# A change to a kernel

A Trainium2 kernel in Tile. Each change is traced through the code before it is run; then its result is given, and at the end why.

## The inputs

From the reference program:

~~~python
D_MODEL = 2048
BATCH = 1
SEQ = 256
DEPTH = 1
NSA_HEADS = 8
NSA_GROUPS = 2
NSA_HPG = NSA_HEADS // NSA_GROUPS
NSA_HD = 128
CMP_LEN = 32
CMP_STRIDE = 16
CMP_HID = 256
SLC_LEN = 64
SLC_TOPK = 16
WINDOW = 512
Q_BLOCK = 128
ML_HEADS = 4
ML_DQK = 128
ML_DV = 256
ML_CHUNK = 64
ML_CONV = 4
D_FF = 5632
FFN_CONV = 3
ALPHA = (2 * DEPTH) ** 0.25
BETA = (8 * DEPTH) ** -0.25
LN_EPS = 1e-5
NEG_INF = -1e30
IN_SIZES = (NSA_HEADS * NSA_HD, 3 * 2 * NSA_GROUPS * NSA_HD, 3 * NSA_HEADS,
            2 * ML_HEADS * ML_DQK, ML_HEADS * ML_DV, 2 * ML_HEADS, ML_HEADS * ML_DV, 2 * D_MODEL)
IN_COLS = (NSA_HEADS * NSA_HD + 3 * 2 * NSA_GROUPS * NSA_HD + 3 * NSA_HEADS
           + 2 * ML_HEADS * ML_DQK + ML_HEADS * ML_DV + 2 * ML_HEADS + ML_HEADS * ML_DV + 2 * D_MODEL)
kernel_name = "nsa_mlstm_convffn_hybrid"
_drawn_inputs = setup_inputs
def setup_inputs(seed: int = 0) -> dict:
    key = jax.random.key(seed)
    ks = jax.random.split(key, 24)
    def nrm(k, shape, scale):
        return jax.random.normal(k, shape, jnp.float32) * scale
    d = D_MODEL
    ml_qk_w = 2 * ML_HEADS * ML_DQK
    f_bias = jnp.linspace(3.0, 6.0, ML_HEADS)[None, :] + nrm(ks[9], (DEPTH, ML_HEADS), 0.1)
    i_bias = nrm(ks[10], (DEPTH, ML_HEADS), 0.1)
    return {
        "x": nrm(ks[0], (BATCH, SEQ, d), 1.0),
        "c": nrm(ks[1], (BATCH, d), 1.0),
        "w_ada": nrm(ks[2], (DEPTH, d, 6 * d), d ** -0.5),
        "b_ada": nrm(ks[3], (DEPTH, 6 * d), 0.01),
        "w_in": nrm(ks[4], (DEPTH, d, IN_COLS), d ** -0.5),
        "cmp_pe": nrm(ks[5], (DEPTH, 2, CMP_LEN, NSA_HD), 0.02),
        "cmp_w1": nrm(ks[6], (DEPTH, 2, CMP_LEN * NSA_HD, CMP_HID), (CMP_LEN * NSA_HD) ** -0.5),
        "cmp_w2": nrm(ks[7], (DEPTH, 2, CMP_HID, NSA_HD), CMP_HID ** -0.5),
        "ml_conv_w": nrm(ks[8], (DEPTH, ML_CONV, ml_qk_w), ML_CONV ** -0.5),
        "ml_conv_b": nrm(ks[11], (DEPTH, ml_qk_w), 0.01),
        "ml_gate_b": jnp.concatenate([i_bias, f_bias], axis=-1),
        "ml_norm_g": 1.0 + nrm(ks[12], (DEPTH, ML_HEADS * ML_DV), 0.02),
        "w_br_nsa": nrm(ks[13], (DEPTH, NSA_HEADS * NSA_HD, d), (NSA_HEADS * NSA_HD) ** -0.5),
        "w_br_ml": nrm(ks[14], (DEPTH, ML_HEADS * ML_DV, d), (ML_HEADS * ML_DV) ** -0.5),
        "w_o": nrm(ks[15], (DEPTH, d, d), BETA * d ** -0.5),
        "w_up": nrm(ks[16], (DEPTH, d, 2 * D_FF), d ** -0.5),
        "ffn_conv_w": nrm(ks[17], (DEPTH, FFN_CONV, D_FF), FFN_CONV ** -0.5),
        "ffn_conv_b": nrm(ks[18], (DEPTH, D_FF), 0.01),
        "w_down": nrm(ks[19], (DEPTH, D_FF, d), BETA * D_FF ** -0.5),
        "ln_g": 1.0 + nrm(ks[20], (DEPTH, 2, d), 0.02),
        "ln_b": nrm(ks[21], (DEPTH, 2, d), 0.01),
    }
def setup_inputs(seed=0):
    import zlib
    import numpy as np
    out = dict(_drawn_inputs(seed))
    spreads = {}
    factors = {'b_ada': 6.782,
     'cmp_pe': 198.59,
     'ml_conv_b': 23.334,
     'ml_norm_g': 92.963,
     'ffn_conv_b': 22.893,
     'ln_b': 3.865}
    for name, (base, spread) in spreads.items():
        noise = np.random.default_rng([zlib.crc32(name.encode()), seed]).standard_normal(out[name].shape)
        drawn = base * np.exp(spread * noise) if base else spread * noise
        out[name] = __import__('jax').numpy.asarray(drawn.astype(out[name].dtype))
    for name, factor in factors.items():
        out[name] = (out[name] * factor).astype(out[name].dtype)
    return out
~~~

## The kernel

This version passes the check below. Parts that the changes do not touch are left out, as marked.

~~~python
from contextlib import ExitStack
import concourse.bass as bass
import concourse.tile as tile
from concourse import mybir
from concourse._compat import with_exitstack
F32 = mybir.dt.float32
F32R = mybir.dt.float32r
AF = mybir.ActivationFunctionType
ALU = mybir.AluOpType
AX = mybir.AxisListType
PSUM = bass.MemoryType.PSUM
P = 128
S = 256
D = 2048
KD = D // P
H, G, HPG, HD = 8, 2, 4, 128
NCMP = 15
CMP_LEN, CMP_STRIDE = 32, 16
MH, MDV = 4, 256
DFF = 5632
KF = DFF // P
ALPHA = 2 ** 0.25
EPS = 1e-5
NEG = -1e30
SCALE = HD ** -0.5
NBLK = 24
NDOWN = 4 * 11
NEV = 100
GROUPS = (3, 6, 7)
STEPS = (((0, 1), (2, 3), (4,), (5,)), ((0, 1), (2, 3), (4, 5), (6,)))
PACE = ((28, 0.51), (54, 0.3), (96, 0.55))
FIRST = 2
HELD = 4
GR1, GR2 = 1.0, 0.5
UR = 0.5
NT2 = 8
RATES = (1.0, 0.75, 0.55)
WB = (7, 4, 4)
NU0, NU1 = 4, 1
NREST = 46
NIDLE = 12, 6
OFFB, OFFA, OFFN = (16, 48), 48, 64
MORD = (0, 2, 1, 3)
PTV = 2
YA = 2
ACOLS = 2596
AW = 392
A_MO, A_G, A_IF, A_V, A_MV = 0, 1024, 1048, 1056, 1568
(R_CW, R_CB, R_PE, R_NG, C_U, C_CADD, C_C01, C_SEL, C_ONE, R_N) = (
    0, 32, 40, 104, 112, 240, 272, 304, 336, 344)
R_ID, R_C, R_BADA, R_HEAD = 0, 128, 144, 240
R_FB, R_FN = 3 * KF, 4 * KF
class Chunks(list):
    def __getitem__(self, i):
        return list.__getitem__(self, i[1])
def order_b(gi):
    kn = GROUPS[gi]
    held, free = range(2 * HELD), range(2 * HELD, 2 * HELD + 8)
    if gi:
        parts = [(ks, g) for ks in STEPS[gi - 1] for g in ((free, held) if ks[-1] == kn - 1 and gi == 1 else (held, free))]
    else:
        parts = [([k], g) for ks in ((0, 1), (2,)) for g in (free, held) for k in ks]
    return [(b, ks) for ks, g in parts for b in g] + [(b, range(kn)) for b in range(16, NBLK)]
@with_exitstack
def build(ctx: ExitStack, tc: tile.TileContext, d, out, dbg=None):
    nc = tc.nc
    dbg = dbg or {}
    def dump(name, ap):
        if name in dbg:
            nc.sync.dma_start(dbg[name], ap)
    p0 = ctx.enter_context(tc.tile_pool(name="p0", bufs=1))
    wp = ctx.enter_context(tc.tile_pool(name="wp", bufs=1))
    psm = ctx.enter_context(tc.tile_pool(name="psm", bufs=4, space=PSUM))
    psa = ctx.enter_context(tc.tile_pool(name="psa", bufs=4, space=PSUM))
    head = p0.tile([P, R_HEAD], F32, name="head")
    prm = cst = p0.tile([P, R_N], F32, name="prm")
    nc.sync.dma_start(head, d["head"])
    epsc = p0.tile([P, 1], F32, name="epsc")
    nc.vector.memset(epsc, EPS)
    modc = p0.tile([P, 6, KD], F32, name="modc")
    parts = p0.tile([P, 2, KD, 2], F32, name="parts")
    st0 = p0.tile([P, 4, 6], F32, name="st_0", tag="st", bufs=2)
    xt = p0.tile([P, 2, D], F32, name="xt", tag="t16")
# ... lines 84 to 87 left out
    def mm(o, lhsT, rhs, start, stop):
        nc.tensor.matmul(o, lhsT, rhs, start=start, stop=stop)
    def t2(shape, name, dt=F32):
        return p0.tile(shape, dt, name=name, tag="t2", bufs=NT2)
    def bank(pool, name, dt=F32):
        return pool.tile([P, 512], dt, name=name, tag="b")
    def load(src, after=None):
        n = src.shape[-1]
        t = wp.tile([P, 1024], F32, name="w", tag="w", bufs=WB[0])
        ins = nc.sync.dma_start(t[:, :n], src)
        if after:
            behind(ins, after)
        return t
    lows, xlows, fresh, moved = [], [], [], []
    def behind(ins, other):
        tc.add_manual_dep(ins.ins, other.ins.name, mybir.DependencyInfo(
            mybir.DependencyClass.NoSync, mybir.DependencyReason.DATA), reason="order")
    def halves(off):
        return [wp.tile([P, 1024 + OFFN], F32R, name=nm, tag=nm, bufs=b)[:, off:off + 1024]
                for nm, b in (("wh", WB[1]), ("wl", WB[2]))]
    def load_split(src, off=0, t=None, after=None):
        n = src.shape[-1]
        if t is None:
            t = load(src)
        wh, wl = halves(off)
        hi = nc.scalar.copy(wh[:, :n], t[:, :n])
        while moved:
            behind(moved.pop(0)(), hi)
        lows.append(nc.vector.tensor_sub(wl[:, :n], t[:, :n], wh[:, :n]))
        if after:
            behind(lows[-1], after)
        if fresh:
            fresh[1] -= 1
            if fresh[1] < 0:
                behind(hi, fresh[0])
                fresh.clear()
        return wh, wl
    def split_into(t, hi, lo):
        nc.scalar.copy(hi, t)
        nc.vector.tensor_sub(lo, t, hi)
    def mm_b(ps, wh, wl, i, xt, k, start, stop):
        a, b = wh[:, i * P:(i + 1) * P], wl[:, i * P:(i + 1) * P]
        mm(ps, a, xt[:, k, 0, :], start, False)
        mm(ps, a, xt[:, k, 1, :], False, False)
        mm(ps, b, xt[:, k, 0, :], False, stop)
    def mm_a(ps, xt, k, t, wh, wl, start, stop):
        xh, xl = xt[:, k, 0, t * P:(t + 1) * P], xt[:, k, 1, t * P:(t + 1) * P]
        mm(ps, xh, wh, start, False)
        mm(ps, xh, wl, False, False)
        mm(ps, xl, wh, False, stop)
    def rstd_steps(var, out_ap, n, nm, after=None):
        t = p0.tile([P, 3, 8], F32, name="rs_" + nm, tag="rs", bufs=4)
# ... lines 140 to 155 left out
    def rstd(var, out_ap, n, nm, after=None):
        for _ in rstd_steps(var, out_ap, n, nm, after):
            pass
# ... lines 159 to 164 left out
    crow = p0.tile([P, D], F32, name="crow")
# ... lines 166 to 173 left out
    def ada_chunk(m, k):
        if ring and ring[0] is None:
            ring.pop(0)
        elif ring:
# ... lines 178 to 181 left out
            wide.append(nc.sync.dma_start(t.rearrange("p (i n) -> p i n", i=2),
                                          d["w_ada"][r:r + 2].rearrange("i p n -> p i n")))
            def products():
                ins = nc.vector.scalar_tensor_tensor(t, t, 1.0, crow, op0=ALU.mult, op1=ALU.mult,
                                                     accum_out=parts[:, row(m), k, 0:1])
                for order in (lows, summed):
                    if order:
                        behind(ins, order[-1])
                while xlows:
                    behind(xlows.pop(0)(), ins)
            yield products, True
            return
        for i in range(2):
            t = load(d["w_ada"][(m * KD + k) * 2 + i])
            def products(t=t, i=i):
                ins = nc.vector.scalar_tensor_tensor(
                    t, t, 1.0, crow[:, i * 1024:(i + 1) * 1024], op0=ALU.mult, op1=ALU.mult,
                    accum_out=parts[:, row(m), k, i:i + 1])
                if lows:
                    behind(ins, lows[-1])
            yield products, i == 1
    def ada_cols(m, n, k0, k1, then=None):
# ... lines 204 to 209 left out
        def last():
            products()
            o, v = modc[:, m:m + n, k0:k1], parts[:, row(m):row(m) + n, k0:k1, :]
            if not one:
                nc.vector.tensor_add(o, v[:, :, :, 0], v[:, :, :, 1])
            summed.append(nc.vector.tensor_add(o, v[:, :, :, 0] if one else o, bada[:, m:m + n, k0:k1]))
            if then:
                then()
        yield last
    def ada_rows(m, dst, c):
        yield from ada_cols(m, 1, 8 * c, 8 * c + 8)
        for _ in range(YA):
            yield
        for i in range(2):
            k = 8 * c + 4 * i
            ps = bank(psa, "ps_adar")
            for j in range(4):
                nc.tensor.transpose(ps[:, j * P:(j + 1) * P],
                                    modc[:, m, k + j:k + j + 1].to_broadcast([P, P]), ident)
            nc.scalar.copy(dst[:, k * P:(k + 4) * P], ps)
        yield
    def run_all(g):
        for f in g:
            if f:
                f()
    class Ticker:
        def __init__(self):
            self.q, self.credit, self.late = [], 0.0, []
        def add(self, g, front=False):
            self.q.insert(min(1, len(self.q)) if front else len(self.q), g)
        def flush(self):
            late, self.late = self.late, []
            for f in late:
                f()
        def tick(self, n):
            self.flush()
            self.credit = self.credit + n if self.q else 0.0
            while self.credit >= 1 and self.q:
                self.credit -= 1
                try:
                    f = next(self.q[0])
                    if f:
                        self.late.append(f)
                except StopIteration:
                    self.q.pop(0)
                    self.credit += 1
        def force(self):
            self.flush()
            f = next(self.q[0], 1)
            if f == 1:
                self.q.pop(0)
            elif f:
                f()
        def drain(self):
            self.flush()
            while self.q:
                run_all(self.q.pop(0))
            self.credit = 0.0
    tk = Ticker()
    gst = ExitStack()
    pg = gst.enter_context(tc.tile_pool(name="pg", bufs=1))
    def big(name, offset=0):
        t = p0.tile([P, 2 * KD * S + OFFN], F32R, name=name, tag="hT")[:, offset:offset + 2 * KD * S]
        return t.rearrange("p (k a b) -> p k a b", k=KD, a=2)
    hT = big("hT")
    nT = pg.tile([P, KD, S], F32, name="nT", tag="u16")
    def ln_stats(src, nm):
        st = p0.tile([P, 4, 6], F32, name="st_" + nm, tag="st", bufs=2)
        for c in range(4):
            nc.vector.bn_stats(st[:, c, :], src[:, c * 512:(c + 1) * 512])
        return ln_aggr(st, nm)
    def nmr(mv):
        nc.vector.tensor_scalar(mv[:, 1:2], mv[:, 0:1], mv[:, 2:3], -1.0, op0=ALU.mult, op1=ALU.mult)
    def ln_start(st, nm):
        mv = p0.tile([P, 3], F32, name="mv_" + nm, tag="mv", bufs=4)
        nc.vector.bn_aggr(mv[:, 0:2], st)
        steps = rstd_steps(mv[:, 1:2], mv[:, 2:3], 1, nm)
        next(steps)
        return mv, steps
    def ln_aggr(st, nm):
        mv, steps = ln_start(st, nm)
        for _ in steps:
            pass
        return mv
    mvx = []
    def normalise(t, c):
        v = xt[:, t, c * 512:(c + 1) * 512]
        nc.scalar.activation(v, v, AF.Identity, bias=mvx[t][:, 1:2], scale=mvx[t][:, 2:3])
    psx = {}
    def turn(p, t):
        if p not in psx:
            psx[p] = bank(psa, "ps_nT")
        for i in range(2):
            k = 2 * p + i
            nc.tensor.transpose(psx[p][:, (2 * i + t) * P:(2 * i + t + 1) * P],
                                xt[:, t, k * P:(k + 1) * P], ident)
    def turned(p):
        if p == 0:
            return nc.scalar.copy(nT[:, 1, :], psx.pop(p)[:, S:])
        return nc.scalar.copy(nT[:, 2 * p:2 * p + 2, :], psx.pop(p).rearrange("p (a b) -> p a b", a=2))
    psb = {}
    def idle(n, w, z):
        ps = bank(psm, "ps_i")
        for i in range(n):
            tc.keep_in_program_order(nc.tensor.matmul(ps, w, z, start=True, stop=True))
    def modulate_in(k0, k1):
        tmp = t2([P, 2, S], "hm")[:, :k1 - k0, :]
        for k in range(k0, k1):
            nc.scalar.activation(tmp[:, k - k0, :], nT[:, k, :], AF.Identity,
                                 bias=modc[:, 0, k:k + 1], scale=modc[:, 1, k:k + 1])
        fresh[:] = [nc.scalar.copy(hT[:, k0:k1, 0, :], tmp), 2]
        xlows.append(lambda: nc.vector.tensor_sub(hT[:, k0:k1, 1, :], tmp, hT[:, k0:k1, 0, :]))
    def modulate_one(k, src):
        tmp = t2([P, S], "hm1")
        for o in (hT[:, k, 0, :], tmp):
            nc.scalar.activation(o, src, AF.Identity, bias=modc[:, 0, k:k + 1], scale=modc[:, 1, k:k + 1])
        return lambda: nc.vector.tensor_sub(hT[:, k, 1, :], tmp, hT[:, k, 0, :])
    ready = [FIRST]
    def ada_mod(k0, k1):
        while k0 < k1:
            k = min(k0 + 2, k1)
            yield from ada_cols(0, 2, k0, k, lambda k0=k0, k=k: (modulate_in(k0, k), ready.append(k)))
            k0 = k
    adaA = pg.tile([P, 2, D], F32, name="adaA", tag="gates0")
    adas = [adaA[:, i, :] for i in range(2)]
    ast = ExitStack()
    pa = ast.enter_context(tc.tile_pool(name="pa", bufs=1))
    accQ = pa.tile([P, H, S], F32, name="accQ")
    accM = pa.tile([P, 8, S], F32, name="accM", tag="m8")
# ... lines 339 to 343 left out
    def one_mod(k, low=lambda f: f()):
        yield from ada_cols(0, 2, k, k + 1, lambda: (low(modulate_one(k, nT[:, k, :])), ready.append(k + 1)))
    first, second, third = ada_cols(0, 2, 0, 1), one_mod(1, later.append), one_mod(2, later.append)
    splits = [halves(OFFB[i % 2]) for i in range(4)]
    begun = [None] * 5
    for j in range(HELD, HELD + 4):
        psb[j] = bank(psm, "ps_b")
    def high(n):
        nc.scalar.copy(splits[n][0], begun[n])
    def low(n):
        lows.append(nc.vector.tensor_sub(splits[n][1], begun[n], splits[n][0]))
    def opened(n, k, b0, w, x, end=False):
        for i in range(8):
            b = b0 + i
            mm(psb[b // 2][:, (b % 2) * S:(b % 2 + 1) * S], splits[n][w][:, i * P:(i + 1) * P], hT[:, k, x, :],
               not (k or w or x or b % 2), end and b % 2 == 1)
    idle(NIDLE[0], zr[:, :P], zr)
    with tc.manual_schedule(engines={mybir.EngineType.DVE, mybir.EngineType.Activation, mybir.EngineType.PE}):
# ... lines 362 to 367 left out
        todo = [next(first) for _ in range(2)]
        begun[0] = load(d["w_in_b"][0])
        sums = [next(second) for _ in range(2)]
        for n in range(1, 4):
            begun[n] = load(d["w_in_b"][n])
        sums += [next(third) for _ in range(2)]
        begun[4] = load(d["w_in_b"][4], wide[-1])
        steps = []
        for t in range(2):
            st = p0.tile([P, 4, 6], F32, name="st_x%d" % t, tag="st", bufs=2)
# ... lines 378 to 385 left out
            mv, g = ln_start(st, "x%d" % t)
            mvx.append(mv)
            steps.append(g)
        normalise(0, 3)
        high(0)
# ... lines 391 to 434 left out
        high(3)
        splits.append(halves(OFFB[0]))
        high(4)
        low(2)
# ... lines 439 to 447 left out
        low(4)
        lows.append(later[1]())
        opened(4, 2, 8, 1, 0)
        opened(4, 2, 8, 0, 1, True)
    identr = pa.tile([P, P], F32R, name="identr")
    maskr = pa.tile([P, P], F32R, name="maskr")
    nc.vector.tensor_copy(identr, ident)
    accC = pa.tile([P, 4, S], F32, name="accC", tag="c4")
    KT = pa.tile([P, G, 2, 2, P], F32, name="KT")
    MV1 = MDV + 1
    projA = pa.tile([P, 2, ACOLS], F32, name="projA")
    mv1 = projA[:, :, A_MV:].rearrange("p t (h v) -> p t h v", v=MV1)
    nc.vector.memset(mv1[:, :, :, MDV:], 1.0)
    def conv():
        for b in range(8):
            cw = lambda j: prm[:, R_CW + 4 * b + j:R_CW + 4 * b + j + 1]
            y = t2([P, S], "cvt")
            nc.scalar.activation(y, accM[:, b, :], AF.Identity, bias=prm[:, R_CB + b:R_CB + b + 1],
                                 scale=cw(3))
            for j in (2, 1, 0):
                sh = 3 - j
                nc.vector.scalar_tensor_tensor(y[:, sh:], accM[:, b, :S - sh], cw(j), y[:, sh:],
                                               op0=ALU.mult, op1=ALU.add)
            nc.scalar.activation(accM[:, b, :], y, AF.Silu)
    kcT = pa.tile([P, 2, 32], F32, name="kcT")
    nc.gpsimd.memset(kcT, 0.0)
    vcm = pa.tile([48, 2, P], F32R, name="vcm")
    selr = pa.tile([36, 4], F32R, name="selr")
    def compress():
# ... lines 477 to 479 left out
        for kv in range(2):
            xe = pa.tile([P, 32, 2, 16], F32, name="xe", tag="xe")
# ... lines 482 to 490 left out
            for i in range(8):
                t = load(d["cmp_w1"][kv * 8 + i])
                for l in range(4):
                    mm(ps[32 * l:32 * l + 32, :256],
# ... lines 495 to 506 left out
            else:
                gt = pa.tile([P, 2, 32], F32, name="gT0")
                nc.scalar.activation(gt, ps[:, :64].rearrange("p (a b) -> p a b", a=2), AF.Gelu_apprx_tanh)
            gTs.append(gt)
        ps = bank(psa, "ps_kc")
        for ho in range(2):
# ... lines 513 to 523 left out
    def dest_b(i):
        if i < 2:
            return accC[:, 2 * i:2 * i + 2, :], None
        if i < 4:
            return KT[:, i - 2].rearrange("p t w k -> p w t k"), "kt"
        if i < 8:
            return accQ[:, 2 * i - 8:2 * i - 6, :], None
        return accM[:, 2 * i - 16:2 * i - 14, :], None
    adaB = p0.tile([P, 2, D], F32, name="adaB", tag="t16")
    ring += [t[:, i, :] for i in range(2) for t in (adaA, adaB)]
    cyclic.append(1)
    gsig = pa.tile([P, 2, 24], F32, name="gsig")
    gview = gsig.rearrange("p t (h b) -> p t h b", b=3)
    so = projA[:, :, A_MO:A_MO + 1024]
    gb = pa.tile([P, 8], F32, name="gb")
    def load_rest():
        msk = t2([P, P], "msk")
        for ins in (nc.sync.dma_start(gb, d["ml_gate_b"][0:1, :].to_broadcast([P, 8])),
                    nc.sync.dma_start(prm, d["prm"]), nc.sync.dma_start(msk, d["msk"])):
            behind(ins, wide[-1])
        for ins in (nc.vector.tensor_copy(maskr, msk), nc.vector.tensor_copy(selr, sel4[0:36, 0:4])):
            behind(ins, lows[-1])
    gif = pa.tile([P, 2, 8], F32, name="gif")
    sm = pa.tile([P, 8, 2, 4], F32, name="sm")
    lf, mn, fc, uc, mc, em, den, rr = [sm[:, i] for i in range(8)]
    sc8 = pa.tile([P, 3, 16], F32, name="sc8")
    cadd = cst[:, C_CADD:C_CADD + 32].rearrange("p (t n) -> p t n", t=2)
    c01 = cst[:, C_C01:C_C01 + 32].rearrange("p (t n) -> p t n", t=2)
    def gate_steps(Pk, nTr):
# ... lines 553 to 573 left out
        mm(ps[:, 0:4], upper, lf[:, 0, :], True, True)
        mm(ps[:, 4:8], ones, lf[:, 0, :], True, False)
        mm(ps[:, 4:8], upper, lf[:, 1, :], False, True)
        nc.vector.tensor_copy(fc, ps[:, :8].rearrange("p (a b) -> p a b", a=2))
        nc.vector.tensor_sub(uc, gif[:, :, 0:4], fc)
# ... lines 579 to 617 left out
    def stream(src, width, per, off=0):
        for i in range(src.shape[0]):
# ... lines 620 to 622 left out
            if n > 4:
                t = load(cut, wide[-1] if ring else None)
                wh, wl = load_split(cut, off[i % 2], t, lows[-1] if n < 7 else None)
            else:
                wh, wl = splits[n]
# ... lines 628 to 635 left out
    def need(k):
        while ready[-1] <= k:
            tk.force()
        while xlows:
            xlows.pop(0)()
    k0 = 0
    for gi, kn in enumerate(GROUPS):
        nxt = gi < len(GROUPS) - 1
        if nxt:
            for ks in STEPS[gi]:
# ... lines 646 to 648 left out
        def work():
            if comp and next(comp[0], 1) is None:
                return
            comp.clear()
            pace = next(r for n, r in PACE if tiles[0] <= n)
            tk.tick((rate or pace) if nxt or c < 3 else GR2)
            if ring:
                tk.flush()
        c = 0
        first, lag = {}, []
        def catch_up():
            for args in lag:
                mm(*args)
            lag.clear()
        for b, ks in order_b(gi):
# ... lines 664 to 669 left out
            for k in ks:
# ... lines 671 to 681 left out
                else:
                    mm(o, wh, hT[:, k0 + k, 0, :], opening, False)
                    mm(o, wl, hT[:, k0 + k, 0, :], False, False)
                    lag.append((o, wh, hT[:, k0 + k, 1, :], False, end))
            if b % 2 == 1 and ks[-1] == kn - 1 and not (whole and nxt):
                catch_up()
# ... lines 688 to 691 left out
                if gi == 0:
                    moved.append(lambda dst=dst, src=src: nc.scalar.copy(dst, src))
                elif whole:
                    nc.scalar.copy(dst, src)
                else:
                    nc.vector.tensor_add(dst, src, dst)
                if not nxt and b == 3:
                    ring.clear()
                    rate = GR1
                    comp.append(compress())
                    tk.add(ada_cols(3, 2, 0, KD))
                if not nxt and b == NBLK - 1:
                    conv()
        for c in range(6):
# ... lines 706 to 714 left out
            for t in range(2):
# ... lines 716 to 719 left out
                if gi == 0:
                    moved.append(lambda dst=dst, src=src: nc.scalar.copy(dst, src))
                else:
                    nc.vector.tensor_add(dst, src, dst)
            if not nxt:
                if c == 2:
                    while comp:
                        work()
                    Pk = pa.tile([P, 16, 48], F32R, name="Pk", tag="c4")
                    nTr = pa.tile([36, 384], F32R, name="nTr", tag="xe")
# ... lines 730 to 736 left out
    def rows_gen(w, i0, tiles, xT, nm):
        pss = [bank(psm, "ps_%s%d" % (nm, t)) for t in range(2)]
        for i in range(tiles):
            wh, wl = load_split(w[i0 + i])
            for j in range(2):
                k = 2 * i + j
                for t in range(2):
                    mm_a(pss[t], xT, k, t, wh[:, j * 512:(j + 1) * 512], wl[:, j * 512:(j + 1) * 512],
                         k == 0, k == 2 * tiles - 1)
            yield
        yield pss
    def rows(w, i0, tiles, xT, rate, nm):
        for pss in rows_gen(w, i0, tiles, xT, nm):
            if pss is None:
                tk.tick(rate)
        return pss
    gates0 = pg.tile([P, OFFN + 2 * NU0 * 512], F32, name="gates0", tag="gates0")[:, OFFN:]
    gates0 = gates0.rearrange("p (u t n) -> p u t n", u=NU0, t=2)
    held = {}
    def fill_gen():
        for u in range(NU0 + NU1):
            for pss in rows_gen(d["w_mg"], u * 8, 8, hT, "mg"):
                if pss is None:
                    yield
            if u < NU0:
                for t in range(2):
                    nc.scalar.copy(gates0[:, u, t, :], pss[t])
            else:
                held[u] = pss
    filler = fill_gen()
    def fill(n, rate=RATES[0]):
        for _ in range(n):
            if next(filler, 1) is None:
                tk.tick(rate)
    y_nsaT = pg.tile([P, H, 2, S], F32R, name="y_nsaT", tag="u16")
    y_mlT = p0.tile([P, 8, 2, S], F32R, name="y_mlT", tag="t16")
    nev = [0]
    marks = {}
    def evac(dst, src):
        nev[0] += 1
        if nev[0] % NEV:
            return nc.scalar.copy(dst, src)
        nc.vector.tensor_copy(dst, src)
    def nsa_probs(g, t):
        Pt = []
        l8 = pa.tile([P, 4, 2], F32, name="l8", tag="l8", bufs=2)
        nm = pa.tile([P, 4, 2], F32, name="nm", tag="nm", bufs=2)
        mr = maskr[:, None, :]
        for b in range(2 if t == 0 else 4):
            ps = bank(psa, "ps_s")
            hs = (2 * b, 2 * b + 1) if t == 0 else (b,)
            for i, hh in enumerate(hs):
# ... lines 789 to 791 left out
                mm(ps[:, i * 256:i * 256 + n], q,
                   KT[:, g, 0:t + 1].rearrange("p t w k -> p (t w k)"), True, False)
                o = ps[:, i * 256 + n - 256:i * 256 + n]
                mm(o.rearrange("p (w k) -> p w k", w=2), identr, mr.to_broadcast([P, 2, P]), False, True)
            pt = t2([P, 2, 2, P], "pt")
            Pt.append(pt)
            src = ps.rearrange("p (a w k) -> p a w k", a=2, w=2)
            if t == 0:
# ... lines 800 to 835 left out
    def nsa_out(g, t, Pt):
# ... lines 837 to 839 left out
        for i, blk in enumerate(blocks):
# ... lines 841 to 854 left out
            v = vcm[:, g, :] if blk is None else projA[:, blk[0], A_V + (blk[1] * 2 + g) * P:
                                                       A_V + (blk[1] * 2 + g + 1) * P]
            late = lambda v=v, pT=pT, n=n, i=i: mm(psy, v, pT[:n], i == 0, i == len(blocks) - 1)
            yield
        late()
# ... lines 860 to 863 left out
    stm = pa.tile([P, MH, 2, 6], F32, name="stm")
    mvm = pa.tile([P, MH, 2, 2], F32, name="mvm")
    def ml_weights(h):
        ps = bank(psa, "ps_w")
        mm(ps[:, :384], selr[:, h:h + 1].to_broadcast([36, P]), nTr, True, False)
        mm(ps.rearrange("p (a b) -> p a b", a=2)[:, :, :P], maskr,
           identr[:, None, :].to_broadcast([P, 2, P]), False, True)
        W = t2([P, 384], "W%d" % h)
        nc.scalar.activation(W[:, :256], ps[:, :256], AF.Exp, bias=uc[:, 0, h:h + 1])
# ... lines 873 to 878 left out
    def ml_num(h, W):
        pn = [bank(psa, "ps_n") for _ in range(2)]
        mm(pn[0][:, :MV1], W[:, 0:P], mv1[:, 0, h], True, True)
        mm(pn[1][:, :MV1], W[:, P:2 * P], mv1[:, 0, h], True, False)
        mm(pn[1][:, :MV1], W[:, 2 * P:3 * P], mv1[:, 1, h], False, True)
        for t in range(2):
            nc.scalar.copy(num[:, h, t], pn[t][:, :MDV])
            nc.vector.tensor_copy(den[:, t, h:h + 1], pn[t][:, MDV:MV1])
        for t in range(2):
            nc.vector.bn_stats(stm[:, h, t, :], num[:, h, t, :])
            nc.vector.bn_aggr(mvm[:, h, t, :], stm[:, h, t, :])
    def ml_norm():
# ... lines 891 to 893 left out
        vr = pa.tile([P, 2, 4], F32, name="vr")
        rs = pa.tile([P, 2, 4], F32, name="rs2")
# ... lines 896 to 909 left out
    def ml_out(h):
        ps = bank(psa, "ps_yT")
        for c in range(2):
            for t in range(2):
                nc.tensor.transpose(ps[:, (2 * c + t) * P:(2 * c + t + 1) * P],
                                    num[:, h, t, c * P:(c + 1) * P], ident)
        for c in range(2):
            ng = prm[:, R_NG + 2 * h + c:R_NG + 2 * h + c + 1]
            src, hi = ps[:, c * S:(c + 1) * S], y_mlT[:, 2 * h + c, 0, :]
            nc.scalar.activation(hi, src, AF.Copy, scale=ng)
            nc.vector.scalar_tensor_tensor(y_mlT[:, 2 * h + c, 1, :], src, ng, hi,
                                           op0=ALU.mult, op1=ALU.subtract)
    def ml_outs():
        for h in range(MH):
            yield
            ml_out(h)
    Ws, Pts = [], {}
    def probs(g, t):
        Pts[g, t] = nsa_probs(g, t)
    def outs(g, t, beside=iter(())):
        for _ in nsa_out(g, t, Pts.pop((g, t))):
            next(beside, None)
            fill(1)
    with tc.manual_schedule(engines={mybir.EngineType.PE}):
# ... lines 934 to 937 left out
        for h in range(MH):
            Ws.append(ml_weights(h))
            fill(1)
        probs(0, 0)
        fill(2)
        num = pa.tile([P, MH, 2, MDV], F32, name="num", tag="m8")
# ... lines 944 to 967 left out
    pm = mst.enter_context(tc.tile_pool(name="pm", bufs=1))
    g1 = pm.tile([P, D], F32, name="g1")
    for c in (1, 0):
        tk.add(ada_rows(2, g1, c), True)
    mgT = pm.tile([P, KD, 2, S], F32R, name="mgT")
    def turn_merged(c, tmps):
        for t in range(2):
            ps = bank(psa, "ps_mT")
            for i in range(4):
                nc.tensor.transpose(ps[:, i * P:(i + 1) * P], tmps[t][:, i * P:(i + 1) * P], ident)
            src = ps.rearrange("p (i s) -> p i s", i=4)
            hi, lo = [mgT[:, 4 * c:4 * c + 4, h, t * P:(t + 1) * P] for h in range(2)]
            nc.scalar.copy(hi, src)
            nc.vector.tensor_sub(lo, src, hi)
    def sigmoids(dst, src):
        for t in range(2):
            ins = nc.scalar.activation(dst[t], src[t], AF.Sigmoid)
            if dst[t] is src[t]:
                behind(ins, marks["last"])
        return dst
    def gate_tiles():
        return [pm.tile([P, 512], F32, name="gt", tag="gt", bufs=6) for _ in range(2)]
# ... lines 990 to 992 left out
    for c in MORD:
        both = []
        for kind, yT in ((1, y_mlT), (0, y_nsaT)):
# ... lines 996 to 1007 left out
            if turn_late:
                turn_late()
                turn_late = None
            both.append(gt)
        for t in range(2):
            nc.vector.tensor_add(both[0][t], both[0][t], both[1][t])
        turn_late = lambda c=c, tmps=both[0]: turn_merged(c, tmps)
    dump("mgT", mgT.bitcast(F32))
    xz = p0.tile([P, 2, D], F32, name="xz", tag="t16")
    lnr = pg.tile([P, 2, D], F32, name="lnr", tag="u16")
    def load_x():
        for t in range(2):
            nc.sync.dma_start(xz[:, t, :], d["x"][t * P:(t + 1) * P, :])
    def load_ln(dst, i):
        nc.sync.dma_start(dst[:, 0, :], d["ln_g"][i:i + 1, :].to_broadcast([P, D]))
        nc.sync.dma_start(dst[:, 1, :], d["ln_b"][i:i + 1, :].to_broadcast([P, D]))
# ... lines 1024 to 1036 left out
    def residual(*args):
        for _ in residual_steps(*args):
            pass
    def proj_rows(xT, kn, w, base, grow, first, st, hold, rate, nm, hooks=()):
        n = 0
        hooks = dict(hooks)
        for c in range(3 if hold else 4):
            pss = [bank(psm, "ps_%s%d" % (nm, t)) for t in range(2)]
            for i in range(kn // 2):
                wh, wl = load_split(w[base + n])
                n += 1
                for j in range(2):
# ... lines 1049 to 1060 left out
        for c in range(2):
            c0 = 1536 + 256 * c
            pss = [bank(psm, "ps_%s%d" % (nm, t)) for t in range(2)]
            for k0 in range(0, kn, 4):
                m = min(4, kn - k0)
                keep = hold(c, k0, m)
                if keep:
                    t_ = load(w[base + n])
                    wh, wl = keep
                    v = t_[:, :m * 256].rearrange("p (k n) -> p k n", k=m)
# ... lines 1071 to 1075 left out
                else:
                    wh, wl = load_split(w[base + n], OFFA)
                    wh, wl = (x[:, :m * 256].rearrange("p (k n) -> p k n", k=m) for x in (wh, wl))
                n += 1
# ... lines 1080 to 1091 left out
            if keep:
                fins.append(fin)
            else:
                run_all(fin)
# ... lines 1096 to 1098 left out
    def scaled(mv, t, c, lg):
        z = xz[:, t, c * 1024:(c + 1) * 1024]
        nc.vector.scalar_tensor_tensor(z, z, mv[:, 0:1], lg[:, c * 1024:(c + 1) * 1024],
                                       op0=ALU.subtract, op1=ALU.mult)
    def shifted(mv, t, c0, c1, lb, acc=None):
        z = xz[:, t, c0:c1]
        nc.vector.scalar_tensor_tensor(z, z, mv[:, 2:3], lb[:, c0:c1], op0=ALU.mult, op1=ALU.add,
                                       accum_out=acc)
    st = [p0.tile([P, 8, 6], F32, name="st1_%d" % t, tag="st1_%d" % t) for t in range(2)]
    hold1 = big("hold1", OFFA)
    hold0 = pg.tile([P, OFFN + KD * 256], F32R, name="hold0", tag="gates0")[:, OFFA:OFFA + KD * 256]
    hold0 = hold0.rearrange("p (k a n) -> p k a n", a=2, n=256)
    def hold_o(c, k, m):
        if c == 0 and k < 4:
            return None
        if c == 0 and k < KD // 2:
            g = [pm.tile([P, 512], F32R, name="gh", tag="gt", bufs=6).rearrange("p (a n) -> p a n", a=2)
                 for _ in range(m)]
            return Chunks(v[:, 0] for v in g), Chunks(v[:, 1] for v in g)
        h = hold1[:, k:k + m] if c else hold0[:, k - KD // 2:k - KD // 2 + m]
        return h[:, :, 0], h[:, :, 1]
    fin0, fin1 = proj_rows(mgT, KD, d["w_o"], 0, g1, True, st, hold_o, RATES[2], "o",
                     ((2, turn_late), (4, load_x), (12, lambda: load_ln(lnr, 0)), (22, tk.drain)))
    zi = pm.tile([P, 512], F32R, name="zi", tag="gt", bufs=6)
    nc.gpsimd.memset(zi.bitcast(F32), 0.0)
    psi = bank(psm, "ps_i")
    def wait(n):
        for _ in range(n):
            tc.keep_in_program_order(nc.tensor.matmul(psi, zi[:, :P], zi, start=True, stop=True))
    n2 = pg.tile([P, OFFN + 2 * D], F32, name="n2", tag="gates0")[:, OFFN:]
    n2 = n2.rearrange("p (t n) -> p t n", t=2)
    h2T = big("h2T")
    sqs = [p0.tile([P, 12], F32, name="sq%d" % t) for t in range(2)]
    nc.gpsimd.memset(sqs[1][:, 5:6], 0.0)
    mv2 = [p0.tile([P, 3], F32, name="mv_n%d" % t, tag="mv", bufs=4) for t in range(2)]
    def first_norm(t, c, mv, wide):
        sq = sqs[t]
        shifted(mv, t, c * 512, (c + wide) * 512, lnr[:, 1, :], sq[:, c:c + 1])
        if c == 0:
            nc.vector.tensor_scalar(sq[:, 8:9], sq[:, 0:1], -1.0 / (wide * 512), None, op0=ALU.mult)
    def squares(t, c, wide):
        sq, o = sqs[t], n2[:, t, c * 512:(c + wide) * 512]
        nc.scalar.activation(o, xz[:, t, c * 512:(c + wide) * 512], AF.Square,
                             bias=sq[:, 8:9], accum_out=sq[:, 4 + c:5 + c])
    def second_stats(t, parts):
        sq, m = sqs[t], mv2[t]
        m0, s1, s2, dm = [sq[:, 8 + i:9 + i] for i in range(4)]
        if len(parts) == 2:
            nc.vector.tensor_add(s1, *[sq[:, i:i + 1] for i in parts])
        else:
            nc.vector.tensor_reduce(s1, sq[:, 0:4], axis=AX.X, op=ALU.add)
        nc.vector.tensor_scalar(dm, s1, 1.0 / D, m0, op0=ALU.mult, op1=ALU.add)
        nc.vector.tensor_scalar(m[:, 0:1], s1, 1.0 / D, None, op0=ALU.mult)
        nc.vector.tensor_mul(dm, dm, dm)
        yield
        if len(parts) == 2:
            nc.vector.tensor_add(s2, *[sq[:, 4 + i:5 + i] for i in parts])
        else:
            nc.vector.tensor_reduce(s2, sq[:, 4:8], axis=AX.X, op=ALU.add)
        nc.vector.scalar_tensor_tensor(m[:, 1:2], s2, 1.0 / D, dm, op0=ALU.mult, op1=ALU.subtract)
        steps = rstd_steps(m[:, 1:2], m[:, 2:3], 1, "n%d" % t)
        yield from steps
        if t == 0:
            nmr(m)
        yield
    def second_norm(t, c0, c1):
        m = mv2[t]
        z, o = xz[:, t, c0:c1], n2[:, t, c0:c1]
        if t == 0:
            nc.scalar.activation(o, z, AF.Identity, bias=m[:, 1:2], scale=m[:, 2:3])
        else:
            nc.vector.tensor_scalar(o, z, m[:, 0:1], m[:, 2:3], op0=ALU.subtract, op1=ALU.mult)
    psn, psu, tmps, ews = {}, {}, {}, []
    acc = [bank(psm, "ps_u%d" % t) for t in range(2)]
    def early_split():
        ews.append(load_split(d["w_up"][len(ews)]))
    def turn2(q, t):
        psn[q, t] = bank(psa, "ps_n2")
        for i in range(4):
            k = 4 * q + i
            nc.tensor.transpose(psn[q, t][:, i * P:(i + 1) * P], n2[:, t, k * P:(k + 1) * P], ident)
    def modulated(q, t, engine):
        src = psn.pop((q, t))
        tmps[q, t] = t2([P, 4, P], "hm")
        for i in range(4):
            k = 4 * q + i
            x, o = src[:, i * P:(i + 1) * P], tmps[q, t][:, i, :]
            if engine is nc.vector:
                nc.vector.tensor_scalar(o, x, modc[:, 4, k:k + 1], modc[:, 3, k:k + 1], op0=ALU.mult, op1=ALU.add)
            else:
                nc.scalar.activation(o, x, AF.Identity, bias=modc[:, 3, k:k + 1], scale=modc[:, 4, k:k + 1])
    def part(q, t, a):
        return h2T[:, 4 * q:4 * q + 4, a, t * P:(t + 1) * P]
    def high_part(q, t):
        nc.scalar.copy(part(q, t, 0), tmps[q, t])
    def low_part(q, t):
        nc.vector.tensor_sub(part(q, t, 1), tmps.pop((q, t)), part(q, t, 0))
    def products(q, t, lo, ks=range(4)):
        for k in [4 * q + i for i in ks]:
            wh, wl = [w[:, k % 2 * 512:(k % 2 + 1) * 512] for w in ews[k // 2]]
            x = h2T[:, k, lo, t * P:(t + 1) * P]
            if lo:
                mm(acc[t], x, wh, False, k == KD - 1)
            else:
                mm(acc[t], x, wh, k == 0, False)
                mm(acc[t], x, wl, False, False)
    for _ in range(4):
        early_split()
    with tc.manual_schedule(engines={mybir.EngineType.DVE, mybir.EngineType.Activation, mybir.EngineType.PE}):
        mva, ra = ln_start(st[0], "z0")
        for c in range(2):
            scaled(mva, 0, c, lnr[:, 0, :])
            next(ra)
        next(ra)
        for c in range(2):
            first_norm(0, 2 * c, mva, 2)
            squares(0, 2 * c, 2)
        run_all(fin0)
        sa, sb = second_stats(0, (0, 2)), second_stats(1, range(4))
        next(sa)
        next(sa)
        next(fin1)
        for _ in sa:
            pass
        run_all(fin1)
        second_norm(0, 0, 512)
        wait(8)
        turn2(0, 0)
        second_norm(0, 512, 1024)
        turn2(1, 0)
        mvb, rb = ln_start(st[1], "z1")
        modulated(0, 0, nc.scalar)
        high_part(0, 0)
        wait(6)
        products(0, 0, 0)
        modulated(1, 0, nc.scalar)
        high_part(1, 0)
        products(1, 0, 0)
        for c in range(2):
            scaled(mvb, 1, c, lnr[:, 0, :])
            next(rb)
        next(rb)
        for c in range(4):
            first_norm(1, c, mvb, 1)
        for c, n in ((0, 2), (2, 1), (3, 1)):
            squares(1, c, n)
        next(sb)
        next(sb)
        second_norm(0, 1024, 1536)
        for _ in sb:
            pass
        dump("x1", xz)
        second_norm(1, 0, 512)
        second_norm(1, 512, 1024)
        wait(7)
        turn2(0, 1)
        turn2(1, 1)
        turn2(2, 0)
        low_part(0, 0)
        low_part(1, 0)
        modulated(0, 1, nc.scalar)
        high_part(0, 1)
        modulated(1, 1, nc.vector)
        high_part(1, 1)
        products(0, 0, 1)
        products(1, 0, 1)
        low_part(0, 1)
        low_part(1, 1)
        second_norm(1, 1024, 1536)
        products(0, 1, 0)
        turn2(2, 1)
        products(0, 1, 1)
        modulated(2, 0, nc.scalar)
        high_part(2, 0)
        modulated(2, 1, nc.vector)
        second_norm(1, 1536, 2048)
        products(1, 1, 0)
        products(1, 1, 1)
        early_split()
        early_split()
        high_part(2, 1)
        second_norm(0, 1536, 2048)
        for t in range(2):
            products(2, t, 0, (0, 1))
        turn2(3, 0)
        turn2(3, 1)
        low_part(2, 0)
        low_part(2, 1)
        modulated(3, 0, nc.scalar)
        modulated(3, 1, nc.vector)
        for t in range(2):
            products(2, t, 0, (2, 3))
        early_split()
        high_part(3, 0)
        early_split()
        high_part(3, 1)
        low_part(3, 0)
        low_part(3, 1)
        for t in range(2):
            products(2, t, 1)
        for i in (0, 2):
            for t in range(2):
                products(3, t, 0, (i, i + 1))
        for t in range(2):
            products(3, t, 1)
    dump("h2T", h2T.bitcast(F32))
    mst.close()
    gst.close()
    pf = ctx.enter_context(tc.tile_pool(name="pf", bufs=1))
    KH = KF // 2
    uTt = pf.tile([P, KH, 2, S], F32R, name="uTt")
    g2 = pf.tile([P, D], F32, name="g2")
    lnr2 = pf.tile([P, 2, D], F32, name="lnr2")
    padu = pf.tile([P, OFFA], F32, name="padu")
    hold2 = pf.tile([P, KH - KD, 2, 256], F32R, name="hold2")
    ffn = pf.tile([P, R_FN], F32, name="ffn")
    nc.sync.dma_start(ffn, d["ffn"])
    def up(j):
        if j < 2:
            ps = bank(psm, "ps_up")
            for t in range(2):
                for b in range(2):
                    c = (2 * b + j) * P
                    nc.tensor.transpose(ps[:, b * S + t * P:b * S + (t + 1) * P], ub[t][:, c:c + P], ident)
        else:
            ps = bank(psm, "ps_up")
            for b in range(2):
                for hf in range(2):
                    wh, wl = load_split(d["w_up"][j * 4 + b * 2 + hf], OFFB[hf])
                    for k in range(8):
                        mm_b(ps[:, b * S:(b + 1) * S], wh, wl, k, h2T, hf * 8 + k, hf == 0 and k == 0,
                             hf == 1 and k == 7)
                    tk.tick(UR)
# ... lines 1332 to 1344 left out
    ub = [t2([P, 512], "ub") for _ in range(2)]
    nc.scalar.copy(ub[0], acc[0])
    nc.vector.tensor_copy(ub[1], acc[1])
    for j in (2, 0, 1, *range(3, KH)):
        up(j)
# ... lines 1350 to 1357 left out
    st3 = [p0.tile([P, 8, 6], F32, name="st3_%d" % t, tag="st1_%d" % t) for t in range(2)]
    hold3 = big("hold3", OFFA)
    def hold(c, k, m):
        if c == 0:
            return None
        h = hold3[:, k:k + m] if k < KD else hold2[:, k - KD:k - KD + m]
        return h[:, :, 0], h[:, :, 1]
    for f in proj_rows(uTt, KH, d["w_down"], NDOWN, g2, False, st3, hold, 0, "d"):
        run_all(f)
    for t in range(2):
# ... lines 1368 to 1373 left out
def _pack_rows(w):
    import numpy as np
    K = w.shape[0]
    r = [_pack_a(w[:, :1536], 512)]
    kp = -(-K // 512) * 512
    t = np.zeros((kp, 512), w.dtype)
    t[:K] = w[:, 1536:]
    t = t.reshape(kp // 512, 4, P, 2, 256).transpose(3, 0, 2, 1, 4)
    r.append(np.ascontiguousarray(t).reshape(-1, P, 1024))
    return np.concatenate(r)
def _pack_b(w, kn):
    K, N = w.shape
    a = w.reshape(K // (P * kn), kn, P, N // P, P)
    return a.transpose(3, 0, 2, 1, 4)
def _pack_u(w, cw, per):
    import numpy as np
    K, N = w.shape
    a = w.reshape(K // P, P, N // cw, cw).transpose(2, 0, 1, 3).reshape(-1, per, P, cw)
    return np.ascontiguousarray(a.transpose(0, 2, 1, 3)).reshape(-1, P, per * cw)
def _pack_a(w, cw):
    import numpy as np
    K, N = w.shape
    a = w.reshape(K // (2 * P), 2, P, N // cw, cw).transpose(3, 0, 2, 1, 4)
    return np.ascontiguousarray(a).reshape(N // cw * (K // (2 * P)), P, 2 * cw)
def pack(inputs):
# ... lines 1399 to 1441 left out
    for gi, kn in enumerate(GROUPS):
        rows = slice(k0 * P, (k0 + kn) * P)
        u = bc[rows].reshape(kn, P, NBLK, P)
        u = np.stack([u[k, :, b, :] for b, ks in order_b(gi) for k in ks]).reshape(-1, 8, P, P)
        tb.append(np.ascontiguousarray(u.transpose(0, 2, 1, 3)).reshape(-1, P, 1024))
        ta.append(_pack_u(ac[rows, :A_MV], AW, 2))
        tv.append(_pack_u(ac[rows, A_MV:], 512, 2))
        k0 += kn
    r["w_in_b"] = np.concatenate(tb)
# ... lines 1451 to 1456 left out
    r["w_o"] = _pack_rows(f["w_o"][0])
    up = f["w_up"][0]
    r["w_up"] = np.stack([_pack_b(up[:, :DFF], 8), _pack_b(up[:, DFF:], 8)], 1).reshape(KF * 4, P, 1024)
    r["w_up"][:8] = _pack_a(np.concatenate([up[:, c:c + 2 * P] for c in (0, DFF)], 1), 512)
    dn = f["w_down"][0]
    r["w_down"] = np.concatenate([_pack_a(dn[:DFF // 2], 512), _pack_rows(dn[DFF // 2:])])
# ... lines 1463 to 1466 left out
def kernel(**inputs):
# ... lines 1468 to 1471 left out
    from concourse.bass_utils import run_bass_kernel_spmd as _run
    nc = _bacc.Bacc("TRN2", target_bir_lowering=False, num_devices=1, dynamic_dma_scratch_size=1024)
    arrays, args = {}, {}
    for name, a in pack(inputs).items():
        arrays["in_%s_dram" % name] = a
        args[name] = nc.dram_tensor("in_%s_dram" % name, a.shape, _mybir.dt.from_np(a.dtype),
                                    kind="ExternalInput").ap()
    o = nc.dram_tensor("out_0_dram", (S, D), _mybir.dt.float32, kind="ExternalOutput").ap()
# ... lines 1480 to 1484 left out
~~~

## The check

Each version is built for the chip and then run in the instruction-level simulator with its race detector on. The run must end, and the outputs must be finite and agree with the reference within bounds. A version can fail by a data race, a semaphore race, a deadlock, NaN or inf, wrong values, a read of memory that it has not written, or a refusal by the build. The simulator fills memory that was never written with NaN and refuses most reads of bytes that still belong to an earlier tile. Tile gives a tile its slot at its first write; tiles of one tag take their slots in the order in which the code first writes them, while other ready work may be reordered; a deadlock over slots is found when the kernel is built. The race detector takes semaphore waits and drains, with what follows from them, as order. Queue order serves between TensorE's matmuls and transposes, except in the row-tile case below; on another engine it does not order a compute instruction's write after an earlier compute instruction's read, whatever the distance. It also counts as data races, when nothing orders them, two engines on one PSUM bank and 32-partition quadrant, reads included; two matmuls from different row tiles of one tiling mode into one bank and quadrant; and two Pool instructions in which different Q7 cores both read or both write the same 16 partitions, the cores being counted from each operand's start partition. A wait on an engine's compute instruction covers its earlier compute instructions. Most reads of SBUF or PSUM bytes last written under another tensor's name are refused, padding included.

## Change 1, to the kernel above

~~~diff
--- before.py
+++ after.py
@@ -1170,8 +1170,13 @@
             nc.vector.tensor_scalar(o, z, m[:, 0:1], m[:, 2:3], op0=ALU.subtract, op1=ALU.mult)
     psn, psu, tmps, ews = {}, {}, {}, []
     acc = [bank(psm, "ps_u%d" % t) for t in range(2)]
+    raws = [load(d["w_up"][i]) for i in range(6)]
     def early_split():
-        ews.append(load_split(d["w_up"][len(ews)]))
+        n = len(ews)
+        ews.append(load_split(d["w_up"][n], t=raws[n] if n < 6 else None))
+    def exact(q, t, i):
+        k = 4 * q + i
+        mm(acc[t], tmps[q, t][:, i, :], raws[k // 2][:, k % 2 * 512:(k % 2 + 1) * 512], k == 0, False)
     def turn2(q, t):
         psn[q, t] = bank(psa, "ps_n2")
         for i in range(4):
@@ -1228,74 +1233,69 @@
         turn2(1, 0)
         mvb, rb = ln_start(st[1], "z1")
         modulated(0, 0, nc.scalar)
-        high_part(0, 0)
-        wait(6)
-        products(0, 0, 0)
+        for i in range(4):
+            exact(0, 0, i)
         modulated(1, 0, nc.scalar)
-        high_part(1, 0)
-        products(1, 0, 0)
+        second_norm(0, 1024, 1536)
         for c in range(2):
             scaled(mvb, 1, c, lnr[:, 0, :])
             next(rb)
         next(rb)
         for c in range(4):
             first_norm(1, c, mvb, 1)
+        exact(1, 0, 0)
+        exact(1, 0, 1)
+        turn2(2, 0)
+        exact(1, 0, 2)
+        exact(1, 0, 3)
         for c, n in ((0, 2), (2, 1), (3, 1)):
             squares(1, c, n)
         next(sb)
         next(sb)
-        second_norm(0, 1024, 1536)
+        modulated(2, 0, nc.scalar)
         for _ in sb:
             pass
         dump("x1", xz)
         second_norm(1, 0, 512)
         second_norm(1, 512, 1024)
-        wait(7)
+        exact(2, 0, 0)
         turn2(0, 1)
+        exact(2, 0, 1)
         turn2(1, 1)
-        turn2(2, 0)
-        low_part(0, 0)
-        low_part(1, 0)
+        exact(2, 0, 2)
+        exact(2, 0, 3)
         modulated(0, 1, nc.scalar)
         high_part(0, 1)
         modulated(1, 1, nc.vector)
         high_part(1, 1)
-        products(0, 0, 1)
-        products(1, 0, 1)
         low_part(0, 1)
         low_part(1, 1)
         second_norm(1, 1024, 1536)
+        second_norm(0, 1536, 2048)
         products(0, 1, 0)
         turn2(2, 1)
         products(0, 1, 1)
-        modulated(2, 0, nc.scalar)
-        high_part(2, 0)
+        early_split()
         modulated(2, 1, nc.vector)
         second_norm(1, 1536, 2048)
         products(1, 1, 0)
-        products(1, 1, 1)
-        early_split()
-        early_split()
-        high_part(2, 1)
-        second_norm(0, 1536, 2048)
-        for t in range(2):
-            products(2, t, 0, (0, 1))
         turn2(3, 0)
         turn2(3, 1)
-        low_part(2, 0)
+        products(1, 1, 1)
+        high_part(2, 1)
+        early_split()
         low_part(2, 1)
         modulated(3, 0, nc.scalar)
         modulated(3, 1, nc.vector)
-        for t in range(2):
-            products(2, t, 0, (2, 3))
+        products(2, 1, 0, (0, 1))
         early_split()
         high_part(3, 0)
+        high_part(3, 1)
         early_split()
-        high_part(3, 1)
+        products(2, 1, 0, (2, 3))
+        products(2, 1, 1)
         low_part(3, 0)
         low_part(3, 1)
-        for t in range(2):
-            products(2, t, 1)
         for i in (0, 2):
             for t in range(2):
                 products(3, t, 0, (i, i + 1))
~~~

### Trace

1. The diff, hunk by hunk.
   - Hunk 1a: `raws` loads `w_up[0..5]` into six `[P, 1024]` F32 tiles of tag `w` (7 slots). `early_split` passes `raws[n]` for n < 6.
   - Hunk 1b: `exact(q, t, i)` is new. It is a matmul of `tmps[q, t][:, i, :]` with half of `raws[k // 2]` into `acc[t]`, `start` at k == 0.
   - Hunk 2, start: `high_part(0, 0)`, `wait(6)`, `products(0, 0, 0)`, `high_part(1, 0)` and `products(1, 0, 0)` go; `exact` on k 0..3 comes. `second_norm(0, 1024, 1536)` moves up.
   - Hunk 2, middle: `exact` on k 4..11, with `turn2(2, 0)` and `modulated(2, 0)` earlier. `wait(7)`, `low_part(0, 0)`, `low_part(1, 0)`, `products(0, 0, 1)`, `products(1, 0, 1)` and `high_part(2, 0)` go.
   - Hunk 2, end: the four `early_split` calls are respaced, `second_norm(0, 1536, 2048)` moves up, `low_part(2, 0)` goes, and the q = 2 products run for t = 1 only.

2. Do the `w` slots suffice? Six raws hold six of seven slots. The load for `w_up[6]` takes the seventh. The load for `w_up[7]` needs `raws[0]` finished; its readers are split 0 and `exact(0, 0, 0)`, `exact(0, 0, 1)` (k = 0, 1), all issued before it. `raws[4]` and `raws[5]` are read last by `exact(2, 0, i)`, k = 8..11, index at most 5. `proj_rows` is partly left out, so how long the raw `w_o` tiles live is not shown; the kept chunks are given `hold1`, `hold0` or `gt` tiles as split destinations. Nothing printed makes a cycle.

3. Do the `wh`/`wl` slots (4 each) form a cycle in the manual order? `ews[0..3]` are split first. `ews[4]` needs the readers of `ews[0]`: `products(0, 1, 0)` and `products(0, 1, 1)`, both written before the first inner `early_split()`. `ews[5]` needs `ews[1]`, k = 2, 3, the same calls. `ews[6]` and `ews[7]` need `products(1, 1, 0)` and `products(1, 1, 1)`, also earlier. PE reaches `products(0, 1, 1)` after `turn2(2, 1)`, which needs `second_norm(1, 1024, 1536)` on DVE; that stands behind `low_part(1, 1)`, which needs `high_part(1, 1)` on ACT, earlier than the split. No cycle.

4. PSUM banks. The `psn` tiles in order are (0,0), (1,0), (2,0), (0,1), (1,1), (2,1), (3,0), (3,1) over four `psa` banks. The fifth needs `modulated(0, 0)`, the sixth `modulated(1, 0)`, the seventh `modulated(2, 0)`, the eighth `modulated(0, 1)`. Each is issued before the transpose that needs it, and its own inputs are earlier still. ACT's `modulated(2, 0)` needs `turn2(2, 0)`, which on PE follows `exact(1, 0, 1)`, needing only `modulated(1, 0)`. This closes too.

5. Is `exact` legal, and is its accumulation right? Both operands are F32 in SBUF, 128 by 128 and 128 by 512, with output one 2 KiB bank. Other printed matmuls such as `mm(pn[0][:, :MV1], W[:, 0:P], ...)` also take F32 operands. For t = 0, k = 0 opens through `exact(0, 0, 0)`, k 1..11 accumulate exactly once each, and `products(3, 0, 0)` and `products(3, 0, 1)` add k 12..15, the last with stop. For t = 1 the products cover q = 0, 1, 2, 3 in high and low. Only one `start` falls on each bank. The Trainium skill's PSUM page says a `first_mm` clears the whole bank's bits; `acc[0]` and `acc[1]` are separate banks, so neither disturbs the other. Both `acc` sums are complete.

6. `tmps`: the eight `hm` tiles match `NT2` = 8. `tmps[2, 0]` stays in the dictionary, which is only Python state. `low_part` pops (0,1), (1,1), (2,1), (3,0), (3,1); all exist. No key error.

7. Moved norms: `second_norm(0, 1024, 1536)` on ACT needs `mv2[0]`, whose generator `sa` is exhausted earlier and ends in `nmr(m)`. It writes `n2[:, 0, 1024:1536]`, read by `turn2(2, 0)` later. `second_norm(0, 1536, 2048)` precedes `turn2(3, 0)`. Nothing unwritten is read here.

8. The removed blocks: who now writes `h2T`? `part(q, t, a)` is `h2T[:, 4 * q:4 * q + 4, a, t * P:(t + 1) * P]`. After the change, high parts are written for (0,1), (1,1), (2,1), (3,0), (3,1), and low parts for the same five pairs. Pairs (0,0), (1,0), (2,0) have no write: k 0..11, a = 0 and 1, columns 0..127. Does anything need them? Inside the manual block, `products` with t = 0 touches q = 3 only, so that block is safe.

9. Following `h2T` outward: after `products(3, t, 1)` come `dump`, the pool closings, the `pf` tiles and `for j in (2, 0, 1, *range(3, KH)): up(j)`. The first call is j = 2, the `else` branch: `mm_b(ps[:, b * S:(b + 1) * S], wh, wl, k, h2T, hf * 8 + k, ...)`. `mm_b` reads `xt[:, k, 0, :]` and `xt[:, k, 1, :]`, all 256 columns. At b = 0, hf = 0, k = 0 it reads `h2T[:, 0, 0, 0:256]`, whose columns 0..127 nobody wrote. The same holds for k 1..11, and for every j from 3 to 21. Only k 12..15 are whole. The left-out lines of `up` come after this loop, and the lines between the manual block and the first `up` are all printed.

10. What do those bytes hold? `h2T = big("h2T")` is a tile of tag `hT` with one slot, following `hold1 = big("hold1", OFFA)`. `hold1` was filled with the kept `w_o` chunks at offset 48 columns, so k = 0 of `h2T` covers bytes of either `hold1` or its leading padding. They were last written under another tensor's name, so the check refuses the read; they are finite, and NaN is not the first sign. Other writes into `h2T` make the tile allocated, so slot assignment does not stop the build at this point.

11. Weighing: slots, banks, accumulation and manual order all close. The missing `high_part`/`low_part` for t = 0, q = 0..2 is certain on every schedule and met at the first matmul of `up(2)`, before any output comparison. The forecast is a refused read of memory still holding another tile's data.

Verdict before the run: it reads memory that it has not written, or goes out of bounds (chance of passing: 3 in 100).

### Result

The version read memory that it had not written, or went out of bounds.

~~~text
RuntimeError: Attempt to read data for sbuf tensor h2T_6450 (id: 926) accessed memory that's potentially conflicting with
  - hT_109 (line 272, id: 14)
  - hold1_5662 (line 272, id: 817)
~~~

## Trying a fix

Steps 8 to 10 found it: `h2T_6450` is the refused tile; `hold1_5662` left columns 48 to 127 of k = 0, and `hT_109` the 48 before. The repair must write both parts of (0, 0), (1, 0), (2, 0) before `up(2)`, leaving the `exact` products as they are.

~~~diff
--- before.py
+++ after.py
@@ -1297,4 +1297,7 @@
         low_part(3, 0)
         low_part(3, 1)
+        for i in range(3):
+            high_part(i, 0)
+            low_part(i, 0)
         for i in (0, 2):
             for t in range(2):
~~~

All eight (q, t) pairs now get both parts, so `h2T` is whole before `up(2)`. The three `hm` tiles live longer, but there are eight in all for `NT2` = 8, and `ub` waits only for these late copies, which wait on nothing written after them. The `w` and `wh`/`wl` slots are untouched. What remains is a fault in the new `exact` products or the left-out lines that the refusal hid. Chance of passing: 90 in 100.

The patched version passed the check.

The run confirms that `h2T` is whole before `up(2)` and that the later copies leave slots and values within the check; it was not run on a chip. The patch cures the fault and keeps every `exact`. The three pairs could also be split right after their `modulated` calls (not run). "`ub` waits only for these late copies" is false: `nc.scalar.copy(ub[0], acc[0])` waits for the products in `acc[0]`.

## Why change 1 failed

The deciding rule is the check's: most reads of SBUF or PSUM bytes last written under another tensor's name are refused, padding included. Before the change, the same `high_part` and `low_part` calls that fed the t = 0 products also filled `h2T` for the later FFN columns.

A chip would be harmed: by the code, `up` would multiply by leftover `w_o` and earlier `hT` data and give wrong FFN values (not run).

The trace in hindsight. Steps 8 to 10 decided it. Step 10 named `hold1`, but called the first 48 columns only its leading padding and did not name `hT`.

Step 2 is false in "`raws[4]` and `raws[5]` are read last by `exact(2, 0, i)`": in the code's order the splits `early_split` makes of `w_up[4]` and `w_up[5]` read them later, after `products(0, 1, 1)` and after `high_part(2, 1)`. Its no-cycle conclusion still stands, and the build got as far as running.

Step 2 also leaned on the partly left-out `proj_rows` for the raw `w_o` tiles. Step 10's remark that the bytes are finite was an inference. The accumulation findings of step 5 fit the pass of the patched version, which keeps `exact`.

To carry over. When a change gives one consumer a new source and drops the writes that fed the old one, list every later reader of the old buffer, and check that each slice they read, here `h2T` over all k and both halves of t, still has a writer.
